# A change to a kernel

A Trainium2 kernel in raw Bass for eight cores. Each change is traced through the code before it is run; then its result is given, and at the end why.

## The inputs

From the reference program:

~~~python
D_MODEL = 4096
BATCH = 4
SEQ = 2048
DEPTH = 1
SGU_WIDTH = D_MODEL
SGU_GROUPS = 16
SGU_GROUP_DIM = SGU_WIDTH // SGU_GROUPS
CHUNK = 128
DIFF_HEADS = 16
DIFF_HEAD_DIM = D_MODEL // (2 * DIFF_HEADS)
DIFF_V_DIM = 2 * DIFF_HEAD_DIM
DIFF_QK_WIDTH = DIFF_HEADS * 2 * DIFF_HEAD_DIM
DIFF_WIDTH = DIFF_HEADS * DIFF_V_DIM
Q_BLOCK = 128
D_FF = 11008
CONV_WIDTH = 3
EPS = 1e-6
NEG_INF = -1e30
IN_SPLITS = (SGU_WIDTH, SGU_WIDTH, DIFF_QK_WIDTH, DIFF_QK_WIDTH, DIFF_WIDTH, SGU_WIDTH, DIFF_WIDTH)
IN_WIDTH = sum(IN_SPLITS)
kernel_name = "hybrid_sgu_diffattn_convffn_adaln"
def setup_inputs(seed: int = 0) -> dict:
    key = jax.random.key(seed)
    ks = jax.random.split(key, 24)
    L, D, F = DEPTH, D_MODEL, D_FF
    nrm = lambda k, shape, s: jax.random.normal(k, shape, jnp.float32) * s
    return {
        "x": nrm(ks[0], (BATCH, SEQ, D), 1.0),
        "c": nrm(ks[1], (BATCH, D), 1.0),
        "w_ada": nrm(ks[2], (L, D, 6 * D), 0.5 * D ** -0.5),
        "b_ada": nrm(ks[3], (L, 6 * D), 0.02),
        "norm1_g": 1.0 + nrm(ks[4], (L, D), 0.02),
        "norm2_g": 1.0 + nrm(ks[5], (L, D), 0.02),
        "w_in": nrm(ks[6], (L, D, IN_WIDTH), D ** -0.5),
        "sgu_norm_g": 1.0 + nrm(ks[7], (L, SGU_WIDTH), 0.02),
        "w_spatial": nrm(ks[8], (L, SGU_GROUPS, CHUNK, CHUNK), CHUNK ** -0.5),
        "b_spatial": 1.0 + nrm(ks[9], (L, SGU_GROUPS, CHUNK), 0.02),
        "q_norm_g": 1.0 + nrm(ks[10], (L, DIFF_HEAD_DIM), 0.02),
        "k_norm_g": 1.0 + nrm(ks[11], (L, DIFF_HEAD_DIM), 0.02),
        "lambda_q1": nrm(ks[12], (L, DIFF_HEAD_DIM), 0.1),
        "lambda_k1": nrm(ks[13], (L, DIFF_HEAD_DIM), 0.1),
        "lambda_q2": nrm(ks[14], (L, DIFF_HEAD_DIM), 0.1),
        "lambda_k2": nrm(ks[15], (L, DIFF_HEAD_DIM), 0.1),
        "subln_g": 1.0 + nrm(ks[16], (L, DIFF_V_DIM), 0.02),
        "w_out": nrm(ks[17], (L, D, D), D ** -0.5),
        "w_ff_up": nrm(ks[18], (L, D, 2 * F), D ** -0.5),
        "conv_w": nrm(ks[19], (L, CONV_WIDTH, 2 * F), CONV_WIDTH ** -0.5),
        "conv_b": nrm(ks[20], (L, 2 * F), 0.02),
        "w_ff_down": nrm(ks[21], (L, F, D), F ** -0.5),
    }
~~~

## The kernel

This version passes the check below. Parts that the changes do not touch are left out, as marked.

~~~python
import math
from contextlib import ExitStack
import numpy as np
import concourse.bass as bass
import concourse.mybir as mybir
from concourse.bass_utils import run_bass_kernel_spmd
F32 = mybir.dt.float32
BF16 = mybir.dt.bfloat16
I32 = mybir.dt.int32
AF = mybir.ActivationFunctionType
ALU = mybir.AluOpType
AX = mybir.AxisListType
EPS = 1e-6
NEG = -30000.0
M0 = 8.0
LAMBDA_INIT = 0.8 - 0.6 * math.exp(-0.3 * 0)
AW = 53208
class Role:
    def __init__(self, c, r):
        S = c.S
        self.r = r
        self.halo = 2 if r else 0
        self.tL = c.MA - 2 if r else 0
        self.tE = S if r else c.MA
        self.sp = (self.tL // 128) * 128
        self.nctx = self.tE
        self.nl = self.tE - self.tL
        self.nout = self.nl - self.halo
        self.lo = self.tL - self.sp
        self.nLh = self.nctx - self.sp
        self.nN = self.sp
        self.nkb = (self.nctx + 127) // 128
        self.chunks = list(range(self.sp // 128, self.nkb))
        self.kp = [min(128, self.nctx - 128 * b) for b in range(self.nkb)]
class Cfg:
    def __init__(self, D=4096, H=16, S=2048, F=11008, B=4, MA=1122):
        self.D, self.H, self.S, self.F, self.B, self.MA = D, H, S, F, B, MA
        self.FC = D // 128
        self.NB = S // 128
        self.FFC = F // 128
        assert D == 256 * H and F % 256 == 0
        self.roles = [Role(self, 0), Role(self, 1)]
        self.NLM = max(r.nl for r in self.roles)
        self.NOM = max(r.nout for r in self.roles)
        o = {}
        n = 0
        for name, w in [("cT", self.FC), ("bada", 6 * self.FC), ("n1g", self.FC), ("n2g", self.FC),
                        ("sgug", self.FC), ("qg", 1), ("kg", 1), ("lam", 4), ("subg", 2),
                        ("convw", 3 * 2 * self.FFC), ("convb", 2 * self.FFC), ("eps", 1),
                        ("bt", self.H * self.NB), ("tri", 128), ("idf", 128)]:
            o[name] = (n, w)
            n += w
        self.coff = o
        self.NCST = n
        self.narrow = [2.0 ** (-8.0 * (h + 1) / H) * 128 > 45.0 for h in range(H)]
class Sem:
    def __init__(self, h, name):
        self.h, self.name, self.count = h, name, 0
class Buf:
    __slots__ = ("name", "last_w", "readers")
    def __init__(self, name, after=()):
        self.name, self.last_w, self.readers = name, None, {}
        for b in after:
            for o in list(b.readers.values()) + ([b.last_w] if b.last_w is not None else []):
                key = ("dma", o.idx) if o.is_dma else o.eng
                p = self.readers.get(key)
                if p is None or p.idx < o.idx:
                    self.readers[key] = o
class Op:
    __slots__ = ("eng", "fns", "deps", "sem", "val", "needs_sig", "is_dma", "idx")
class SemPool:
    def __init__(self, nc, stack):
        self.nc, self.stack, self.h = nc, stack, []
    def get(self, i):
        while len(self.h) <= i:
            self.h.append(self.stack.enter_context(self.nc.semaphore(f"s{len(self.h)}")))
        return self.h[i]
class Prog:
    ENG = ("pe", "act", "dve", "pool", "sp")
    def __init__(self, pool):
        self.pool_ = pool
        self.nsem = 0
        self.q = {e: [] for e in self.ENG}
        self.nops = 0
    def sem(self, name):
        s = Sem(self.pool_.get(self.nsem), name + "_" + str(self.nsem))
        self.nsem += 1
        return s
    def op(self, eng, fns, reads=(), writes=(), dsem=None, deps=(), acc=False):
        if callable(fns):
            fns = [fns]
        o = Op()
        o.eng, o.fns, o.is_dma = eng, fns, dsem is not None
        o.sem = o.val = None
        o.needs_sig = False
        o.idx = self.nops
        self.nops += 1
        dd = {}
        for d in deps:
            if d is not None:
                dd[id(d)] = d
        for b in reads:
            if b.last_w is not None:
                dd[id(b.last_w)] = b.last_w
        for b in writes:
            if b.last_w is not None and not (acc and b.last_w.eng == eng and not b.last_w.is_dma):
                dd[id(b.last_w)] = b.last_w
            for r in b.readers.values():
                if not (r.eng == "pe" and eng == "pe" and not r.is_dma):
                    dd[id(r)] = r
        o.deps = list(dd.values())
        for d in o.deps:
            d.needs_sig = True
        key = ("dma", o.idx) if o.is_dma else eng
        for b in reads:
            b.readers[key] = o
        for b in writes:
            b.last_w = o
            b.readers = {}
        if o.is_dma:
            o.sem = dsem
            dsem.count += 16 * len(fns)
            o.val = dsem.count
            o.needs_sig = True
        self.q[eng].append(o)
        return o
# ... lines 127 to 161 left out
class Arena:
    def __init__(self, ap, start, end, after=()):
        self.ap, self.top, self.end, self.after = ap, start, end, list(after)
        self.bufs = []
    def alloc(self, shape, dt):
        n = 1
        for s in shape[1:]:
            n *= s
        words = n if dt == F32 else (n + 1) // 2
        off = self.top
        self.top += words
        assert self.top <= self.end, f"arena overflow {self.top} > {self.end}"
        v = self.ap[0:shape[0], off:off + words]
        if dt != F32:
            v = v.bitcast(dt)[:, 0:n]
        if len(shape) == 3:
            v = v.rearrange("p (a b) -> p a b", a=shape[1])
        elif len(shape) == 4:
            v = v.rearrange("p (a b c) -> p a b c", a=shape[1], b=shape[2])
        return v
    def buf(self, name):
        b = Buf(name, self.after)
        self.bufs.append(b)
        return b
    def fits(self, words):
        return self.top + words <= self.end
class Ring:
    def __init__(self, P, A, name, n, shape, dt, with_sem=True):
        self.v = [A.alloc(shape, dt) for _ in range(n)]
        self.b = [A.buf(f"{name}{i}") for i in range(n)]
        self.s = [P.sem(f"{name}{i}") for i in range(n)] if with_sem else None
        self.n, self.i = n, 0
    def next(self):
        k = self.i % self.n
        self.i += 1
        return k
def even(n, mx):
    k = (n + mx - 1) // mx
    out, t = [], 0
    for i in range(k):
        w = (n - t + (k - i) - 1) // (k - i)
        out.append((t, w))
        t += w
    return out
def emit(P, c, R, T):
    D, H, S, F, FC, NB, FFC = c.D, c.H, c.S, c.F, c.FC, c.NB, c.FFC
    nl, nout, halo, lo, nLh, nN, nctx = R.nl, R.nout, R.halo, R.lo, R.nLh, R.nN, R.nctx
    chunks, nkb, kpart, tL = R.chunks, R.nkb, R.kp, R.tL
    NCH = len(chunks)
    arena, pb = T.arena, T.pb
    Bpb = [Buf(f"pb{i}") for i in range(8)]
    fcv = lambda ap: ap.rearrange("(fc p) t -> p fc t", p=128)
    SCALE = 128.0 ** -0.5
    r0 = R.r == 0
    SW = 2700
    SA = Arena(arena, 0, SW)
# ... lines 218 to 223 left out
    rvA = SA.alloc([128, NCH], F32); BrvA = Buf("rvA")
    sst = SA.alloc([128, NCH], F32); sst2 = SA.alloc([128, NCH], F32)
    ssq = SA.alloc([128, NCH, D // 256], F32); Bssq = Buf("ssq")
    wsum = SA.alloc([128, 2 * FFC], F32); Bwsum = Buf("wsum")
    mskt = SA.alloc([128, 256], BF16); Bmsk = Buf("msk")
    cst = SA.alloc([128, c.NCST], F32); Bcst = Buf("cst")
    WW = max(FC * 128, 4096)
    HLW = max(FC * nLh // 2, 16384)
    W0 = SW
    HL0 = SW + 3 * WW
    Z0 = HL0 + HLW
    STG = 5440
    ZN1 = AW - STG
    assert nN * FC // 2 <= ZN1 - Z0
    def cc(name, i=0, w=1):
        o, _ = c.coff[name]
        return cst[:, o + i:o + i + w]
# ... lines 241 to 243 left out
    epsc = cc("eps")
    P.op("sp", [lambda e: e.dma_start(out=cst, in_=T.cst_d)], writes=[Bcst], dsem=P.sem("cst"))
    P.op("sp", [lambda e: e.dma_start(out=mskt, in_=T.msk_d)], writes=[Bmsk], dsem=P.sem("msk"))
    P.op("dve", lambda e: e.memset(ones_f, 1.0), writes=[Bones])
    P.op("dve", lambda e: e.memset(ones_b, 1.0), writes=[Bones])
    P.op("dve", lambda e: e.memset(ssq, 0.0), writes=[Bssq])
    P.op("act", lambda e: e.activation(out=csil, in_=cc("cT", 0, FC), func=AF.Silu), reads=[Bcst], writes=[Bsil])
    PW = 512 if r0 else 256
    NPW = D // PW
    wslot, wbufs, wsem = {}, {}, {}
    for k in range(3):
        wslot[k] = arena[:, W0 + k * WW:W0 + k * WW + FC * 128].bitcast(BF16).rearrange("p (a b) -> p a b", a=FC)
        wbufs[k] = [Buf(f"w{k}")]
        wsem[k] = P.sem(f"w{k}")
    if r0:
        for k, a, bb in (("A", W0, wbufs[0] + wbufs[1]), ("B", Z0, [Buf("wB")])):
            wslot[k] = arena[:, a:a + FC * 256].bitcast(BF16).rearrange("p (a b) -> p a b", a=FC)
            wbufs[k] = bb
            wsem[k] = P.sem(f"w{k}")
    class WStream:
        def __init__(self):
            self.specs, self.slots, self.issued, self.pos, self.enabled = [], [], 0, 0, {0, 1, 2, "A"}
        def add(self, w_ap, c0, slots, w=256):
            n = len(self.specs)
            self.specs.append((w_ap, c0, w))
            self.slots.append(slots[self.nadd % len(slots)])
            self.nadd += 1
            return n
        def prefetch(self):
            while self.issued < len(self.specs):
                j = self.issued
                k = self.slots[j]
                if k not in self.enabled:
                    return
                for q in self.slots[self.pos:j]:
                    if any(b in wbufs[k] for b in wbufs[q]):
                        return
                w_ap, c0, w = self.specs[j]
                src = w_ap.rearrange("(kc p) c -> p kc c", p=128)[:, :, c0:c0 + w]
                P.op("pool", lambda e, k=k, src=src: e.dma_start(out=wslot[k], in_=src), writes=wbufs[k], dsem=wsem[k])
                self.issued += 1
        def take(self, i, pos=None):
            self.pos = i if pos is None else pos
            self.prefetch()
            assert self.issued > i
            k = self.slots[i]
            return wslot[k], list(wbufs[k])
    WS = WStream()
    WS.nadd = 0
    OU, OVA, OQ, OK_, OVB, OGA, OGB = [i * D for i in range(7)]
    NPV = D // 256
    wid = {}
    wide = ("A", "B") if r0 else (0, 1, 2)
    for name, off in (("vA", OVA), ("u", OU), ("K", OK_), ("V", OVB)):
        for p in range(NPW):
            wid[name, p] = WS.add(T.w_in, off + p * PW, wide, PW)
    if r0:
        WS.nadd = 0
    for p in range(NPV):
        wid["Q", p] = WS.add(T.w_in, OQ + p * 256, (2, 0, 1) if r0 else (0, 1, 2))
    WS.nadd = 0
    for h in range(H):
        wid["gA", h] = WS.add(T.w_in, OGA + h * 256, (0, 1))
        wid["gB", h] = WS.add(T.w_in, OGB + h * 256, (0, 1))
    WS.nadd = 0
    for p in range(NPV):
        wid["o", p] = WS.add(T.w_out, p * 256, (0, 1) if r0 else (0, 1, 3))
    WS.nadd = 0
    for q in range(F // 256):
        wid["ug", q] = WS.add(T.w_up, q * 256, (0, 1, 3))
        wid["uv", q] = WS.add(T.w_up, F + q * 256, (0, 1, 3))
    wslot[3] = wslot[2]
    wbufs[3] = [Buf("w3")]
    wsem[3] = wsem[2]
    bg = []
    def bg_pop(n=1):
        for _ in range(n):
            if bg:
                bg.pop(0)()
    pending = []
    def flush_pending(full=False):
        for _ in range(len(pending)):
            pending.pop(0)()
        while full and pending:
            pending.pop(0)()
    rr = {}
    def rot(name, banks):
        k = rr.get(name, 0)
        rr[name] = k + 1
        return banks[k % len(banks)]
    hist = []
    def mm_group(psap, pairs, reads, bank):
        n = len(pairs)
        fns = [(lambda e, l=l, r=r, i=i: e.matmul(psap, lhsT=l, rhs=r, start=(i == 0), stop=(i == n - 1)))
               for i, (l, r) in enumerate(pairs)]
        o = P.op("pe", fns, reads=reads, writes=[Bpb[bank]], acc=True)
        hist.append(o)
        return o
    P.op("dve", lambda e: e.tensor_tensor(out=lp, in0=cc("lam", 0, 2), in1=cc("lam", 2, 2), op=ALU.mult), reads=[Bcst], writes=[Blam])
    P.op("pe", lambda e: e.matmul(pb[5][:, 0:2], lhsT=ones_f, rhs=lp, start=True, stop=True), reads=[Blam, Bones], writes=[Bpb[5]])
    P.op("act", lambda e: e.activation(out=le, in_=pb[5][:, 0:2], func=AF.Exp), reads=[Bpb[5]], writes=[Blam])
    P.op("dve", lambda e: e.tensor_tensor(out=lt, in0=le[:, 1:2], in1=le[:, 0:1], op=ALU.subtract), reads=[Blam], writes=[Blam])
    P.op("dve", lambda e: e.tensor_scalar_add(out=neglam, in0=lt, scalar1=-LAMBDA_INIT), reads=[Blam], writes=[Blam])
    P.op("dve", lambda e: e.tensor_scalar_mul(out=subc, in0=cc("subg", 0, 2), scalar1=1.0 - LAMBDA_INIT), reads=[Bcst], writes=[Blam])
    P.op("dve", lambda e: e.tensor_tensor(out=wsum, in0=cc("convw", 0, 2 * FFC), in1=cc("convw", 2 * FFC, 2 * FFC), op=ALU.add), reads=[Bcst], writes=[Bwsum])
    P.op("dve", lambda e: e.tensor_tensor(out=wsum, in0=wsum, in1=cc("convw", 4 * FFC, 2 * FFC), op=ALU.add), reads=[Bcst], writes=[Bwsum])
    GB = [0, 1, 2, 3, 7]
    PCS = [(0, FC // 2), (FC // 2, FC * 3 // 4), (FC * 3 // 4, FC)]
    piece = lambda fc: sum(fc >= z for a, z in PCS[:-1])
    hL = arena[:, HL0:HL0 + FC * nLh // 2].bitcast(BF16).rearrange("p (a b) -> p a b", a=FC)
    tilesL = even(nLh, 384)
    BhT = [[Buf(f"hL{i}{q}") for q in range(3)] for i in range(len(tilesL))]
    BhL = [b for x in BhT for b in x]
    hLr = lambda a, b, hs=(0, 1, 2): [BhT[i][q] for i, (t0, tw) in enumerate(tilesL) if t0 < b and t0 + tw > a for q in hs]
    Zn = Arena(arena, Z0, ZN1)
    Zs = Arena(arena, ZN1, AW)
    GW = min(2048, D // 2)
    ad0 = Ring(P, Zn, "ad0", 4, [128, GW], F32)
    acc0 = Ring(P, Zn, "acc0", 1, [128, GW], F32, with_sem=False)
    rsL = Zn.alloc([128, nLh], F32)
    BrsL = [Zn.buf(f"rsL{i}") for i in range(len(tilesL))]
    tilesN = even(nN, 384) if nN else []
    XW = max(w for _, w in tilesL + tilesN)
    xin = Ring(P, Zs, "xin", 10, [128, XW], F32)
    rsN = Zs.alloc([128, max(nN, 1)], F32)
    xuse, xnext = [], [0]
    def x_issue(upto):
        while xnext[0] <= min(upto, len(xuse) - 1):
            i = xnext[0]
            fc, a, tw = xuse[i]
            k = i % xin.n
            P.op("sp", lambda e, k=k, fc=fc, a=a, tw=tw: e.dma_start(out=xin.v[k][:, 0:tw], in_=T.xT[fc * 128:(fc + 1) * 128, a:a + tw]),
                 writes=[xin.b[k]], dsem=xin.s[k])
            xnext[0] += 1
    def x_take(i):
        x_issue(i + xin.n - 2)
        return i % xin.n
    BrsN = [Zs.buf(f"rsN{i}") for i in range(len(tilesN))]
    def ada_units(ring, acc, cols, paced=False, eng="dve"):
        units = []
        todo = [(c0, gw, kc) for c0, gw in cols for kc in range(FC)]
        state = {"issued": 0}
        prev = []
        def issue(upto):
            while state["issued"] <= min(upto, len(todo) - 1):
                c0, gw, kc = todo[state["issued"]]
                k = ring.next()
                P.op("sp", lambda e, k=k, c0=c0, kc=kc, gw=gw: e.dma_start(out=ring.v[k][:, 0:gw], in_=T.w_ada[kc * 128:(kc + 1) * 128, c0:c0 + gw]), writes=[ring.b[k]], dsem=ring.s[k],
                     deps=hist[-3:-2] if paced else ())
                state["issued"] += 1
        for i, (c0, gw, kc) in enumerate(todo):
            def unit(i=i, c0=c0, gw=gw, kc=kc):
                issue(i + ring.n - 1)
                k = i % ring.n
                if kc == 0:
                    acc.next()
                a = (acc.i - 1) % acc.n
                if kc == 0:
                    while prev:
                        prev.pop(0)()
                    P.op(eng, lambda e: e.tensor_scalar(out=acc.v[a][:, 0:gw], in0=ring.v[k][:, 0:gw], scalar1=csil[:, kc:kc + 1], scalar2=None, op0=ALU.mult),
                         reads=[ring.b[k], Bsil], writes=[acc.b[a]])
                else:
                    P.op(eng, lambda e: e.scalar_tensor_tensor(out=acc.v[a][:, 0:gw], in0=ring.v[k][:, 0:gw], scalar=csil[:, kc:kc + 1], in1=acc.v[a][:, 0:gw],
                                                                 op0=ALU.mult, op1=ALU.add), reads=[ring.b[k], Bsil], writes=[acc.b[a]])
                if kc == FC - 1:
                    def fin():
                        j0 = c0 // 128
                        P.op("pe", [(lambda e, l=l: e.matmul(pb[6][:, j0 + l:j0 + l + 1], lhsT=acc.v[a][:, l * 128:(l + 1) * 128], rhs=ones_f[:, 0:1],
                                                             start=True, stop=True)) for l in range(gw // 128)],
                             reads=[acc.b[a], Bones], writes=[Bpb[6]], acc=True)
                    prev.append(fin)
            units.append(unit)
            if kc == FC - 1:
                units.append(lambda: None)
        def last():
            while prev:
                prev.pop(0)()
        units.append(last)
        return units
    def rsqrt(eng_out, src, n, reads, writes):
        P.op("act", lambda e: e.activation(out=eng_out, in_=src, func=AF.Ln, bias=epsc, scale=1.0 / n), reads=reads + [Bcst], writes=writes)
        P.op("act", lambda e: e.activation(out=eng_out, in_=eng_out, func=AF.Exp, scale=-0.5), writes=writes)
    late = []
    def stat_units(rs, Brs, tiles, t00):
        units = []
        for ti, (t0, tw) in enumerate(tiles):
            for fc in range(FC):
                def unit(ti=ti, t0=t0, tw=tw, fc=fc, ix=len(xuse)):
                    k = x_take(ix)
                    if fc == 0:
                        P.op("act", lambda e: e.activation(out=rs[:, t0:t0 + tw], in_=xin.v[k][:, 0:tw], func=AF.Square), reads=[xin.b[k]], writes=[Brs[ti]])
                    else:
                        P.op("act", lambda e: e.activation(out=xin.v[k][:, 0:tw], in_=xin.v[k][:, 0:tw], func=AF.Square), writes=[xin.b[k]])
                        P.op("pool", lambda e: e.tensor_tensor(out=rs[:, t0:t0 + tw], in0=rs[:, t0:t0 + tw], in1=xin.v[k][:, 0:tw], op=ALU.add),
                             reads=[xin.b[k]], writes=[Brs[ti]])
                units.append(unit)
                xuse.append((fc, t00 + t0, tw))
            def fin(ti=ti, t0=t0, tw=tw):
                bk = rot("st", [4, 5])
                P.op("pe", lambda e: e.matmul(pb[bk][:, 0:tw], lhsT=ones_f, rhs=rs[:, t0:t0 + tw], start=True, stop=True),
                     reads=[Brs[ti], Bones], writes=[Bpb[bk]])
                rsqrt(rs[:, t0:t0 + tw], pb[bk][:, 0:tw], D, [Bpb[bk]], [Brs[ti]])
            late.append((len(units) + 2, fin))
            if ti == len(tiles) - 1:
                units += [lambda: None, lambda: None]
            while late and (late[0][0] <= len(units) or ti == len(tiles) - 1):
                n, f = late.pop(0)
                units.insert(min(n, len(units)), f)
        return units
    def fill_units(hv, Bh, rs, Brs, tiles, t00, fcs):
        units = []
        hold = []
        for ti, (t0, tw) in enumerate(tiles):
            for fc in fcs:
                def unit(ti=ti, t0=t0, tw=tw, fc=fc, ix=len(xuse)):
                    k = x_take(ix)
                    xv = xin.v[k][:, 0:tw]
                    P.op("dve", lambda e: e.scalar_tensor_tensor(out=xv, in0=xv, scalar=s1c[:, fc:fc + 1], in1=rs[:, t0:t0 + tw], op0=ALU.mult, op1=ALU.mult),
                         reads=[Brs[ti], Bmod[piece(fc)]], writes=[xin.b[k]])
                    while hold:
                        hold.pop(0)()
                    hold.append(lambda: P.op("act", lambda e: e.activation(out=hv[:, fc, t0:t0 + tw], in_=xv, func=AF.Identity, bias=shift1(fc), scale=1.0),
                                             reads=[xin.b[k], Bmod[piece(fc)]], writes=[Bh[ti][piece(fc)]], acc=True))
                units.append(unit)
                xuse.append((fc, t00 + t0, tw))
            def flush():
                while hold:
                    hold.pop(0)()
            units.append(flush)
        return units
    def interleave(ua, us, z=None):
        na, ns = len(ua), len(us)
        z = z or na
        for i in range(na):
            ua[i]()
            for q in us[min(i, z) * ns // z:min(i + 1, z) * ns // z]:
                q()
    def pcols(a, z):
        w = (z - a) * 128
        return [(off + a * 128 + g, min(GW, w)) for off in (D, 0) for g in range(0, w, min(GW, w))]
    hcols = [pcols(a, z) for a, z in PCS]
    ua = ada_units(ad0, acc0, sum(hcols, []))
    cuts = [0] + [sum(len(c) for c in hcols[:i + 1]) * (FC + 1) + 1 for i in range(2)] + [len(ua)]
    us = stat_units(rsL, BrsL, tilesL, R.sp)
    uf = [fill_units(hL, BhT, rsL, BrsL, tilesL, R.sp, range(a, z)) for a, z in PCS]
    def mod1(q):
        a, z = PCS[q]
        P.op("dve", lambda e: e.tensor_tensor(out=modT[:, a:z], in0=pb[6][:, a:z], in1=cc("bada", a, z - a), op=ALU.add),
             reads=[Bpb[6], Bcst], writes=[Bmod[q]])
        P.op("dve", lambda e: e.tensor_tensor(out=modT[:, FC + a:FC + z], in0=pb[6][:, FC + a:FC + z], in1=cc("bada", FC + a, z - a), op=ALU.add),
             reads=[Bpb[6], Bcst], writes=[Bmod[q]], acc=True)
        P.op("dve", lambda e: e.scalar_tensor_tensor(out=s1c[:, a:z], in0=modT[:, FC + a:FC + z], scalar=1.0, in1=cc("n1g", a, z - a),
                                                     op0=ALU.add, op1=ALU.mult), reads=[Bcst], writes=[Bmod[q]])
    PB0 = [0, 1, 2, 3, 7, 4]
    NH = min(6, NCH)
    KH = PCS[1][1]
    def first_part(ci):
        wv, wb = WS.take(wid["vA", 0])
        b = chunks[ci]
        t0, M, bk = b * 128 - R.sp, kpart[b], PB0[ci]
        P.op("pe", [(lambda e, kc=kc: e.matmul(pb[bk][0:M, 0:PW], lhsT=hL[:, kc, t0:t0 + M], rhs=wv[:, kc, :], start=(kc == 0), stop=False)) for kc in range(KH)],
             reads=wb + hLr(t0, t0 + M, (0, 1)), writes=[Bpb[bk]], acc=True)
    interleave(ua[:cuts[1]], us, cuts[1] - 1)
    mod1(0)
    WS.prefetch()
    interleave(ua[cuts[1]:cuts[2]], uf[0])
    mod1(1)
    u3 = ua[cuts[2]:]
    n3 = len(u3) * 3 // 5
    interleave(u3[:n3], uf[1])
    n4 = len(u3) - n3
    for i, u in enumerate(u3[n3:]):
        u()
        for ci in range(i * NH // n4, (i + 1) * NH // n4):
            first_part(ci)
    if r0:
        wbufs["B"][0] = Buf("wB", ad0.b)
        WS.enabled.add("B")
        WS.prefetch()
    mod1(2)
    for u in uf[2]:
        u()
    ZnA = Arena(arena, Z0, ZN1, Zn.bufs)
    if nN:
        hN = ZnA.alloc([128, FC, nN], BF16)
        BhN = [ZnA.buf(f"hN{i}") for i in range(len(tilesN))]
        bg += stat_units(rsN, BrsN, tilesN, 0) + fill_units(hN, [[b, b, b] for b in BhN], rsN, BrsN, tilesN, 0, range(FC))
    def hblk(b):
        t0 = b * 128
        if t0 < R.sp:
            return hN, t0, [BhN[i] for i, (a, w) in enumerate(tilesN) if a < t0 + 128 and a + w > t0]
        return hL, t0 - R.sp, hLr(t0 - R.sp, t0 - R.sp + 128)
    DW = {}
    def store(key, out, in_, b, sem, eng="sp"):
        DW.setdefault(key, []).append(P.op(eng, lambda e: e.dma_start(out=out, in_=in_), reads=[b], dsem=sem))
    adW = min(1024 if r0 else 512, D)
    adcols = [(g, adW) for g in range(2 * D, 6 * D, adW)]
    if r0:
        ZnT = Arena(arena, ZN1 - 4 * adW - 4 * PW // 2, ZN1, Zn.bufs)
        stgA = Ring(P, ZnT, "stgA", 3, [128, PW], BF16)
        ad1 = Ring(P, ZnT, "ad1", 4, [128, adW], F32)
    else:
        stgA = Ring(P, Zs, "stgA", 3, [128, PW], BF16)
    junkA = ZnT if r0 else Zs
    junk = junkA.alloc([128, PW], BF16)
    Bjunk = junkA.buf("junk")
    def proj_arena():
        A = Arena(arena, ZN1, AW, Zs.bufs)
        acc1 = Ring(P, A, "acc1", 1, [128, adW], F32, with_sem=False)
        ad = ad1 if r0 else Ring(P, A, "ad1", 4, [128, adW], F32)
        bg.extend(ada_units(ad, acc1, adcols, True))
        stg = Ring(P, A, "stg", 3, [128, 512], BF16)
        sqb = Ring(P, A, "sqb", 2, [128, 512], BF16, with_sem=False)
        rq = Ring(P, A, "rq", 2 if r0 else 3, [128, 512], F32, with_sem=False)
        return A, stg, sqb, rq
    nl_tiles = even(nl, 512)
    HP = PW // 256
    slow = 1.0 if r0 else 0.4
    cols = {"u": 2 * NPV * nl * slow, "K": 2 * NPV * nctx, "V": NPW * nkb * PW, "Q": 2 * NPV * nl * slow}
    if r0:
        cols["vA"] = (NPW - 1) * NCH * PW
    tot = sum(cols.values())
    bgc = [0, 0, 0]
    def bg_pace(w):
        bgc[0] += w
        want = int(bgc[0] * bgc[1] * 1.05 / tot) + 1
        while bgc[2] < want and bg:
            bg_pop()
            bgc[2] += 1
# ... lines 574 to 577 left out
    for p in range(NPW):
        wv, wb = WS.take(wid["vA", p])
        for ci, b in enumerate(chunks):
            hv, t0, Bh = hblk(b)
            M = kpart[b]
            if p == 0 and ci < NH:
                bk = PB0[ci]
                P.op("pe", [(lambda e, kc=kc, t0=t0, M=M, bk=bk, hv=hv, wv=wv: e.matmul(pb[bk][0:M, 0:PW], lhsT=hv[:, kc, t0:t0 + M], rhs=wv[:, kc, :], start=False, stop=(kc == FC - 1)))
                            for kc in range(KH, FC)], reads=wb + Bh, writes=[Bpb[bk]], acc=True)
            else:
                bk = rot("g", GB)
                mm_group(pb[bk][0:M, 0:PW], [(hv[:, kc, t0:t0 + M], wv[:, kc, :]) for kc in range(FC)], wb + Bh, bk)
            k = stgA.next()
            sv = stgA.v[k][0:M, :]
            P.op("act", lambda e, sv=sv, bk=bk, M=M: e.activation(out=sv, in_=pb[bk][0:M, 0:PW], func=AF.Gelu), reads=[Bpb[bk]], writes=[stgA.b[k]])
            P.op("act", lambda e, sv=sv, ci=ci, p=p, M=M: e.activation(out=junk[0:M, 0:PW], in_=sv, func=AF.Square, accum_out=ssq[0:M, ci, p:p + 1]),
                 reads=[stgA.b[k]], writes=[Bjunk, Bssq])
            for q in range(HP):
                DW.setdefault(("vA", p * HP + q), [])
            o = P.op("act", lambda e, ci=ci, p=p, M=M, sv=sv: e.dma_start(out=T.vA_s[ci * 128:ci * 128 + M, p * PW:(p + 1) * PW], in_=sv), reads=[stgA.b[k]], dsem=stgA.s[k])
            for q in range(HP):
                DW["vA", p * HP + q].append(o)
# ... lines 600 to 604 left out
    if not r0:
        while bg:
            bg_pop()
    P.op("dve", lambda e: e.tensor_reduce(out=sst, in_=ssq, axis=AX.X, op=ALU.add), reads=[Bssq], writes=[BrvA])
    P.op("act", lambda e: e.activation(out=sst2, in_=sst, func=AF.Sqrt, bias=epsc, scale=1.0 / D), reads=[BrvA, Bcst], writes=[BrvA])
    P.op("dve", lambda e: e.reciprocal(out=rvA, in_=sst2), reads=[BrvA], writes=[BrvA])
    if not r0:
        Zs2, stg, sqb, rq = proj_arena()
        bgc[1] = len(bg)
    for p in range(NPW):
        wv, wb = WS.take(wid["u", p])
        for l in range(2 * HP):
            g = 2 * HP * p + l
            for (t0, tw) in nl_tiles:
                bk = rot("g", GB)
                mm_group(pb[bk][:, 0:tw], [(wv[:, kc, l * 128:(l + 1) * 128], hL[:, kc, lo + t0:lo + t0 + tw]) for kc in range(FC)],
                         wb + hLr(lo + t0, lo + t0 + tw), bk)
                k = stg.next()
                P.op("act", lambda e, k=k, bk=bk, tw=tw: e.activation(out=stg.v[k][:, 0:tw], in_=pb[bk][:, 0:tw], func=AF.Gelu), reads=[Bpb[bk]], writes=[stg.b[k]])
                store(("u", g // 2), T.uT_s[g * 128:(g + 1) * 128, t0:t0 + tw], stg.v[k][:, 0:tw], stg.b[k], stg.s[k], "act")
                bg_pace(tw * slow)
    def epi_qk(key, gname, bk, tw, dst):
        a = sqb.next()
        P.op("act", lambda e: e.activation(out=sqb.v[a][:, 0:tw], in_=pb[bk][:, 0:tw], func=AF.Square), reads=[Bpb[bk]], writes=[sqb.b[a]])
        def rest():
            xb = rot("st", [4, 5])
            P.op("pe", lambda e: e.matmul(pb[xb][:, 0:tw], lhsT=ones_b, rhs=sqb.v[a][:, 0:tw], start=True, stop=True),
                 reads=[sqb.b[a], Bones], writes=[Bpb[xb]])
            r = rq.next()
            rsqrt(rq.v[r][:, 0:tw], pb[xb][:, 0:tw], 128, [Bpb[xb]], [rq.b[r]])
            k = stg.next()
            P.op("dve", lambda e: e.scalar_tensor_tensor(out=stg.v[k][:, 0:tw], in0=pb[bk][:, 0:tw], scalar=cc(gname), in1=rq.v[r][:, 0:tw],
                                                         op0=ALU.mult, op1=ALU.mult), reads=[Bpb[bk], rq.b[r], Bcst], writes=[stg.b[k]])
            pending.append(lambda: store(key, dst, stg.v[k][:, 0:tw], stg.b[k], stg.s[k], "act"))
        pending.append(rest)
    for p in range(NPW):
        wv, wb = WS.take(wid["K", p])
        for l in range(2 * HP):
            g = 2 * HP * p + l
# ... lines 644 to 651 left out
    for p in range(NPW):
        wv, wb = WS.take(wid["V", p])
        for b in range(nkb):
            hv, t0, Bh = hblk(b)
            M = kpart[b]
# ... lines 657 to 668 left out
    def halloc(shape, dt, name):
        n = 1
        for s in shape[1:]:
            n *= s
        w = n if dt == F32 else (n + 1) // 2
        for A in fit:
            if A.fits(w):
                return A.alloc(shape, dt), A.buf(name)
        assert False, ("no room", name, w, [(A.top, A.end) for A in fit])
    def halloc2(n, shape, dt, name):
        z = [halloc(shape, dt, f"{name}{i}") for i in range(n)]
        return [a for a, _ in z], [b for _, b in z]
    fit[:] = [ZnH]
    VST = 260
# ... lines 683 to 698 left out
    def load_kvq(h):
        k = h % 2
        P.op("sp", [lambda e: e.dma_start(out=hk[k], in_=hrow(T.kT_s, h)[:, :, 0:nctx])], writes=[Bhk[k]], dsem=s_hk[k], deps=DW["K", h])
        P.op("sp", [lambda e: e.dma_start(out=hq[k], in_=hrow(T.qT_s, h)[:, :, 0:nl])], writes=[Bhq[k]], dsem=s_hq[k], deps=DW["Q", h])
        fns = [lambda e: e.dma_start(out=hv_[k][:, 0:nfull, 0:256], in_=T.vB_s[0:nfull * 128, :].rearrange("(kb p) c -> p kb c", p=128)[:, :, h * 256:(h + 1) * 256])]
        if nfull < nkb:
            fns.append(lambda e: e.dma_start(out=hv_[k][0:kpart[-1], nfull, 0:256], in_=T.vB_s[nfull * 128:nctx, h * 256:(h + 1) * 256]))
        P.op("sp", fns, writes=[Bhv[k]], dsem=s_hv[k], deps=DW["V", h])
    def load_sgu(h):
        P.op("sp", [lambda e: e.dma_start(out=hu, in_=hrow(T.uT_s, h)[:, :, 0:nl])], writes=[Bhu], dsem=s_hu, deps=DW["u", h])
        fns = [lambda e: e.dma_start(out=hva[:, 0:nfA, :], in_=T.vA_s[0:nfA * 128, :].rearrange("(kb p) c -> p kb c", p=128)[:, :, h * 256:(h + 1) * 256])]
        if nfA < NCH:
            fns.append(lambda e: e.dma_start(out=hva[0:kpart[-1], nfA, :], in_=T.vA_s[nfA * 128:nfA * 128 + kpart[-1], h * 256:(h + 1) * 256]))
        P.op("sp", fns, writes=[Bhva], dsem=s_hva, deps=DW["vA", h])
        P.op("sp", [lambda e: e.dma_start(out=hws, in_=T.ws_d[h]), lambda e: e.dma_start(out=hbs, in_=T.bs_d[h])],
             writes=[Bhws, Bhbs], dsem=s_hws)
# ... lines 715 to 734 left out
    W3H.after = list(wbufs[2])
# ... lines 736 to 738 left out
        ZnH.after = ZnH.after + ZnT.bufs
# ... lines 740 to 767 left out
    def nx(name, n):
        k = cnt[name] % n
        cnt[name] += 1
        return k
    def qk(h, q0, q1, kb):
# ... lines 773 to 775 left out
        W = q1 - qs
# ... lines 777 to 791 left out
        for a, z, ix in segs:
# ... lines 793 to 811 left out
    def attn_epi(h, b, a, z):
        M = z - a
# ... lines 814 to 826 left out
    def tail(h):
        k = h % 2
        out = []
        def t0_():
            P.op("act", lambda e: e.activation(out=srh[k], in_=sqh[k], func=AF.Sqrt, bias=epsc, scale=1.0 / 256), reads=[Bsqh[k], Bcst], writes=[Bsrh[k]])
            P.op("dve", lambda e: e.reciprocal(out=srh[k], in_=srh[k]), writes=[Bsrh[k]])
            P.op("dve", lambda e: e.tensor_tensor(out=wsm, in0=hws, in1=cc("tri", 0, 128), op=ALU.mult), reads=[Bhws, Bcst], writes=[Bwsm])
            for ci in range(NCH):
                P.op("dve", lambda e, ci=ci: e.tensor_scalar_mul(out=wsj[ci], in0=wsm, scalar1=rvA[:, ci:ci + 1]), reads=[Bwsm, BrvA], writes=[Bwsj[ci]])
        out.append(t0_)
        for (q0, q1) in qtiles:
            def sc(q0=q0, q1=q1):
                for b in range(q0 // 128, (q1 + 127) // 128):
                    j, M = k * nblk + b - b0, min(q1, b * 128 + 128) - max(q0, b * 128)
                    P.op("dve", lambda e, j=j, M=M, b=b: e.tensor_scalar_mul(out=ob[j][0:M, :], in0=ob[j][0:M, :], scalar1=srh[k][0:M, b - b0:b - b0 + 1]),
                         reads=[Bsrh[k]], writes=[Bob[j]])
# ... lines 843 to 886 left out
        for (q0, q1) in qtiles:
            def tr(q0=q0, q1=q1):
                W = q1 - q0
# ... lines 890 to 912 left out
    CK = 8 if FC % 8 == 0 else FC
# ... lines 914 to 941 left out
    def load_y(h):
        b = Buf(f"yT{h}", BhL)
        ByT[h] = b
        P.op("sp", [lambda e: e.dma_start(out=yT[:, 2 * h:2 * h + 2, :], in_=hrow(T.yT_s, h)[:, :, 0:nl])], writes=[b], dsem=P.sem(f"yT{h}"), deps=DW["y", h])
# ... lines 946 to 981 left out
    OB = [2, 3, 4, 5, 6, 7, 0, 1]
    og = [(p, l, ti) for p in range(NPV) for l in range(2) for ti in range(len(nl_tiles))]
    NF = min(6, len(og), 4 * len(nl_tiles))
    obank = {}
    def out_mm(i, c0, c1):
        p, l, ti = og[i]
        t0, tw = nl_tiles[ti]
        wv, wb = WS.take(wid["o", p], wid["o", 0] if i < NF else None)
        if c0 == 0:
            obank[i] = rot("o", OB)
        bk = obank[i]
        P.op("pe", [(lambda e, kc=kc: e.matmul(pb[bk][:, 0:tw], lhsT=wv[:, kc, l * 128:(l + 1) * 128], rhs=yT[:, kc, t0:t0 + tw],
                                               start=(kc == 0), stop=(kc == FC - 1))) for kc in range(c0, c1)],
             reads=wb + [b for b in ByT[c0 // 2:(c1 + 1) // 2]], writes=[Bpb[bk]], acc=True)
        return bk
# ... lines 997 to 1005 left out
    assert all(b is not None for b in ByT)
    hb = Zn.bufs + Zs2.bufs + ZnH.bufs + ZsH.bufs + (ZnT.bufs if r0 else [])
    A3 = Arena(arena, W0 + 2 * WW, W0 + 3 * WW, W3H.bufs + wbufs[2])
    AZ = Arena(arena, Z0, AW, hb)
# ... lines 1010 to 1013 left out
        wbufs[3] = [Buf("w3o", A3.after)]
# ... lines 1015 to 1022 left out
    def xo_load(i):
        if i >= len(og):
            return
        p, l, ti = og[i]
        t0, tw = nl_tiles[ti]
        k = i % 3
        cg = 2 * p + l
        P.op("sp", lambda e: e.dma_start(out=xo[k][:, 0:tw], in_=T.xT[cg * 128:(cg + 1) * 128, tL + t0:tL + t0 + tw]), writes=[Bxo[k]], dsem=s_xo[k])
# ... lines 1031 to 1033 left out
        t0, tw = nl_tiles[ti]
# ... lines 1035 to 1048 left out
    for i, (p, l, ti) in enumerate(og):
        out_group(i, p, l, ti)
    P.op("dve", lambda e: e.tensor_copy(out=h2[:, :, nl:nl + 1], in_=modT[:, 3 * FC:4 * FC].rearrange("p (a b) -> p a b", b=1)), reads=[Bmod[-1]], writes=[Bh2[-1]])
    AH = Arena(arena, HL0, Z0, ByT + BhL)
    NA = nout + 2
# ... lines 1054 to 1061 left out
    for (t0, tw) in nl_tiles:
# ... lines 1063 to 1068 left out
        wbufs[3] = [Buf("w3u", A3.bufs)]
        WS.enabled.add(3)
    cw = lambda jj, ch: cc("convw", jj * 2 * FFC + ch)
    ut = even(nl + 1, 512)
    def conv(src, dst, Bs, Bd, ch, i):
        P.op("dve", lambda e: e.tensor_scalar(out=dst, in0=src[:, 0:nout], scalar1=cw(0, ch), scalar2=cbp[:, i:i + 1], op0=ALU.mult, op1=ALU.add),
             reads=[Bs, Bcst, Bcbp[i]], writes=[Bd])
        P.op("dve", lambda e: e.scalar_tensor_tensor(out=dst, in0=src[:, 1:nout + 1], scalar=cw(1, ch), in1=dst, op0=ALU.mult, op1=ALU.add),
             reads=[Bs, Bcst], writes=[Bd])
        P.op("dve", lambda e: e.scalar_tensor_tensor(out=dst, in0=src[:, 2:nout + 2], scalar=cw(2, ch), in1=dst, op0=ALU.mult, op1=ALU.add),
             reads=[Bs, Bcst], writes=[Bd])
    aw = nout // 2
    acts, Bact = {}, {}
    outs = []
    def act_load(a, kc, m, af, eng="sp"):
        v = arena[:, a:a + m * aw].bitcast(BF16).rearrange("p (a b) -> p a b", a=m)
        b = Buf(f"act{kc}", af)
        P.op(eng, [lambda e: e.dma_start(out=v, in_=T.actT_s.rearrange("(kc p) t -> p kc t", p=128)[:, kc:kc + m, 0:nout])],
             writes=[b], dsem=P.sem(f"ac{kc}"), deps=[o for j in range(kc, kc + m) for o in DW["act", j]])
        for j in range(m):
            acts[kc + j] = v[:, j, :]
            Bact[kc + j] = b
# ... lines 1091 to 1124 left out
    DS = Arena(arena, 6 * FC, SW, Sbufs)
    xd = Ring(P, DS, "xd", 3, [128, tdm], F32)
    KG = 4
    DWS = Arena(arena, W0 + 2 * WW, W0 + 3 * WW, wbufs[3])
# ... lines 1129 to 1141 left out
    def wd_issue(upto):
        while dis[0] <= min(upto, len(dspec) - 1):
            cg, k0 = dspec[dis[0]]
            k = dis[0] % wd.n
            m = min(KG, FFC - k0)
            src = T.w_down.rearrange("(kc p) c -> p kc c", p=128)[:, k0:k0 + m, cg * 256:(cg + 1) * 256]
            P.op("pool", lambda e, k=k, m=m, src=src: e.dma_start(out=wd.v[k][:, 0:m, :], in_=src), writes=[wd.b[k]], dsem=wd.s[k])
            dis[0] += 1
# ... lines 1150 to 1163 left out
    def xd_load(i):
        if i >= len(ev):
            return
        cg, l, ti = ev[i]
        t0, tw = td[ti]
        r = (2 * cg + l) * 128
        k = i % xd.n
        P.op("act", lambda e: e.dma_start(out=xd.v[k][:, 0:tw], in_=T.x1T_s[r:r + 128, halo + t0:halo + t0 + tw]), writes=[xd.b[k]], dsem=xd.s[k], deps=DW["x1"])
# ... lines 1172 to 1213 left out
def build(c):
    D, H, S, F = c.D, c.H, c.S, c.F
    nc = bass.Bass("TRN2", target_bir_lowering=False)
    T = Tens()
    dt_in = lambda n, s, d=F32: nc.dram_tensor(n, s, d, kind="ExternalInput").ap()
    scr = lambda n, s, d=BF16: nc.dram_tensor(n, s, d, kind="Internal").ap()
    T.role = dt_in("role", [1, 16], I32)
    T.xT = dt_in("xT", [D, S])
    T.cst_d = dt_in("cst", [128, c.NCST])
    T.msk_d = dt_in("msk", [128, 256], BF16)
    T.ws_d = dt_in("ws", [H, 128, 128])
    T.bs_d = dt_in("bs", [H, 128, 128])
    T.w_ada = dt_in("w_ada", [D, 6 * D])
    T.w_in = dt_in("w_in", [D, 7 * D])
    T.w_out = dt_in("w_out", [D, D])
    T.w_up = dt_in("w_up", [D, 2 * F])
    T.w_down = dt_in("w_down", [F, D])
    T.outT = nc.dram_tensor("outT", [D, c.NOM], F32, kind="ExternalOutput").ap()
    T.kT_s = scr("kT_s", [D, S]); T.vB_s = scr("vB_s", [S, D]); T.qT_s = scr("qT_s", [D, c.NLM])
    T.uT_s = scr("uT_s", [D, c.NLM]); T.vA_s = scr("vA_s", [S, D]); T.yT_s = scr("yT_s", [D, c.NLM])
    T.x1T_s = scr("x1T_s", [D, c.NLM], F32); T.actT_s = scr("actT_s", [F, c.NOM])
    with ExitStack() as st:
        T.arena = st.enter_context(nc.sbuf_tensor("arena", [128, AW], F32))[:, :]
        T.pb = [st.enter_context(nc.psum_tensor(f"pb{i}", [128, 512], F32)) for i in range(8)]
        pool = SemPool(nc, st)
        s_role = st.enter_context(nc.semaphore("s_role"))
        rt = T.arena[0:1, 0:16].bitcast(I32)
        progs = []
        for R in c.roles:
            P = Prog(pool)
            emit(P, c, R, T)
            progs.append(P)
        def both(eng, e):
            e.wait_ge(s_role, 16)
            r = e.value_load(rt[0:1, 0:1])
            with e.If(r > 0):
                progs[1].replay(eng, e)
            with e.Else():
                progs[0].replay(eng, e)
        with nc.Block() as block:
            @block.tensor
            def _(e):
                both("pe", e)
            @block.scalar
            def _(e):
                both("act", e)
            @block.vector
            def _(e):
                both("dve", e)
            @block.gpsimd
            def _(e):
                both("pool", e)
            @block.sync
            def _(e):
                e.dma_start(out=rt, in_=T.role).then_inc(s_role, 16)
                both("sp", e)
    return nc
def host_inputs(c, inp, core):
    b, half = core // 2, core % 2
    D, H = c.D, c.H
    f32 = np.float32
    xT = np.ascontiguousarray(inp["x"][b].T)
    colT = lambda v: np.ascontiguousarray(np.asarray(v, f32).reshape(-1, 128).T)
    cst = np.zeros((128, c.NCST), f32)
    def put(name, arr):
        o, w = c.coff[name]
        arr = np.asarray(arr, f32)
        assert arr.shape == (128, w), (name, arr.shape, w)
        cst[:, o:o + w] = arr
# ... lines 1283 to 1307 left out
    bs = np.asarray(inp["b_spatial"][0], f32)
# ... lines 1309 to 1316 left out
def assemble(c, results):
    out = np.zeros((c.B, c.S, c.D), np.float32)
    for core, r in enumerate(results):
        b, half = core // 2, core % 2
        if half:
            out[b, c.MA:, :] = r["outT"][:, 0:c.S - c.MA].T
        else:
            out[b, 0:c.MA, :] = r["outT"][:, 0:c.MA].T
    return out
_NC_CACHE = {}
def kernel(**inputs):
    c = Cfg()
    inp = {k: np.asarray(v) for k, v in inputs.items()}
    if "nc" not in _NC_CACHE:
        _NC_CACHE["nc"] = build(c)
    nc = _NC_CACHE["nc"]
    in_maps = [host_inputs(c, inp, core) for core in range(8)]
    res = run_bass_kernel_spmd(nc, in_maps, core_ids=list(range(8)))
    return assemble(c, res.results)
~~~

## The check

Each version is built for the chip and then run in the instruction-level simulator with its race detector on. The run must end, and the outputs must be finite and agree with the reference within bounds. A version can fail by a data race, a semaphore race, a deadlock, NaN or inf, wrong values, a read of memory that it has not written, or a refusal by the build. The simulator fills memory that was never written with NaN and refuses most reads of bytes that still belong to an earlier tile.

## Change 1, to the kernel above

~~~diff
--- before.py
+++ after.py
@@ -352,6 +352,10 @@
     piece = lambda fc: sum(fc >= z for a, z in PCS[:-1])
     hL = arena[:, HL0:HL0 + FC * nLh // 2].bitcast(BF16).rearrange("p (a b) -> p a b", a=FC)
     tilesL = even(nLh, 384)
+    RA = FC // 4
+    resb = [[Buf(f"xr{j}{i}") for i in range(len(tilesL))] for j in range(RA)]
+    resv = [arena[:, HL0 + (FC // 2) * nLh // 2 + j * nLh:HL0 + (FC // 2) * nLh // 2 + (j + 1) * nLh] for j in range(RA)]
+    resh = sum(resb, [])
     BhT = [[Buf(f"hL{i}{q}") for q in range(3)] for i in range(len(tilesL))]
     BhL = [b for x in BhT for b in x]
     hLr = lambda a, b, hs=(0, 1, 2): [BhT[i][q] for i, (t0, tw) in enumerate(tilesL) if t0 < b and t0 + tw > a for q in hs]
@@ -362,6 +366,13 @@
     acc0 = Ring(P, Zn, "acc0", 1, [128, GW], F32, with_sem=False)
     rsL = Zn.alloc([128, nLh], F32)
     BrsL = [Zn.buf(f"rsL{i}") for i in range(len(tilesL))]
+    W2 = Arena(arena, W0 + 2 * WW, W0 + 3 * WW)
+    for A in (W2, Zn):
+        while len(resv) < FC // 2 and A.fits(nLh):
+            resv.append(A.alloc([128, nLh], F32))
+            resb.append([A.buf(f"xr{len(resb)}{i}") for i in range(len(tilesL))])
+    NRES = len(resv)
+    WS.enabled.discard(2)
     tilesN = even(nN, 384) if nN else []
     XW = max(w for _, w in tilesL + tilesN)
     xin = Ring(P, Zs, "xin", 10, [128, XW], F32)
@@ -370,10 +381,10 @@
     def x_issue(upto):
         while xnext[0] <= min(upto, len(xuse) - 1):
             i = xnext[0]
-            fc, a, tw = xuse[i]
+            fc, a, tw, dst, db = xuse[i]
             k = i % xin.n
-            P.op("sp", lambda e, k=k, fc=fc, a=a, tw=tw: e.dma_start(out=xin.v[k][:, 0:tw], in_=T.xT[fc * 128:(fc + 1) * 128, a:a + tw]),
-                 writes=[xin.b[k]], dsem=xin.s[k])
+            P.op("sp", lambda e, k=k, fc=fc, a=a, tw=tw, dst=dst: e.dma_start(out=xin.v[k][:, 0:tw] if dst is None else dst, in_=T.xT[fc * 128:(fc + 1) * 128, a:a + tw]),
+                 writes=[xin.b[k]] + db, dsem=xin.s[k])
             xnext[0] += 1
     def x_take(i):
         x_issue(i + xin.n - 2)
@@ -425,20 +436,23 @@
         P.op("act", lambda e: e.activation(out=eng_out, in_=src, func=AF.Ln, bias=epsc, scale=1.0 / n), reads=reads + [Bcst], writes=writes)
         P.op("act", lambda e: e.activation(out=eng_out, in_=eng_out, func=AF.Exp, scale=-0.5), writes=writes)
     late = []
-    def stat_units(rs, Brs, tiles, t00):
+    def stat_units(rs, Brs, tiles, t00, keep=0):
         units = []
         for ti, (t0, tw) in enumerate(tiles):
             for fc in range(FC):
-                def unit(ti=ti, t0=t0, tw=tw, fc=fc, ix=len(xuse)):
+                res = resv[fc][:, t0:t0 + tw] if fc < keep else None
+                rb = [resb[fc][ti]] if fc < keep else []
+                def unit(ti=ti, t0=t0, tw=tw, fc=fc, ix=len(xuse), res=res, rb=rb):
                     k = x_take(ix)
+                    src = xin.v[k][:, 0:tw] if res is None else res
                     if fc == 0:
-                        P.op("act", lambda e: e.activation(out=rs[:, t0:t0 + tw], in_=xin.v[k][:, 0:tw], func=AF.Square), reads=[xin.b[k]], writes=[Brs[ti]])
+                        P.op("act", lambda e: e.activation(out=rs[:, t0:t0 + tw], in_=src, func=AF.Square), reads=[xin.b[k]] + rb, writes=[Brs[ti]])
                     else:
-                        P.op("act", lambda e: e.activation(out=xin.v[k][:, 0:tw], in_=xin.v[k][:, 0:tw], func=AF.Square), writes=[xin.b[k]])
+                        P.op("act", lambda e: e.activation(out=xin.v[k][:, 0:tw], in_=src, func=AF.Square), reads=rb, writes=[xin.b[k]])
                         P.op("pool", lambda e: e.tensor_tensor(out=rs[:, t0:t0 + tw], in0=rs[:, t0:t0 + tw], in1=xin.v[k][:, 0:tw], op=ALU.add),
                              reads=[xin.b[k]], writes=[Brs[ti]])
                 units.append(unit)
-                xuse.append((fc, t00 + t0, tw))
+                xuse.append((fc, t00 + t0, tw, res, rb))
             def fin(ti=ti, t0=t0, tw=tw):
                 bk = rot("st", [4, 5])
                 P.op("pe", lambda e: e.matmul(pb[bk][:, 0:tw], lhsT=ones_f, rhs=rs[:, t0:t0 + tw], start=True, stop=True),
@@ -451,22 +465,27 @@
                 n, f = late.pop(0)
                 units.insert(min(n, len(units)), f)
         return units
-    def fill_units(hv, Bh, rs, Brs, tiles, t00, fcs):
+    def fill_units(hv, Bh, rs, Brs, tiles, t00, fcs, keep=0):
         units = []
         hold = []
         for ti, (t0, tw) in enumerate(tiles):
             for fc in fcs:
                 def unit(ti=ti, t0=t0, tw=tw, fc=fc, ix=len(xuse)):
-                    k = x_take(ix)
-                    xv = xin.v[k][:, 0:tw]
+                    if fc < keep:
+                        x_issue(ix + xin.n - 2)
+                        xv, xb = resv[fc][:, t0:t0 + tw], resb[fc][ti]
+                    else:
+                        k = x_take(ix)
+                        xv, xb = xin.v[k][:, 0:tw], xin.b[k]
                     P.op("dve", lambda e: e.scalar_tensor_tensor(out=xv, in0=xv, scalar=s1c[:, fc:fc + 1], in1=rs[:, t0:t0 + tw], op0=ALU.mult, op1=ALU.mult),
-                         reads=[Brs[ti], Bmod[piece(fc)]], writes=[xin.b[k]])
+                         reads=[Brs[ti], Bmod[piece(fc)]], writes=[xb])
                     while hold:
                         hold.pop(0)()
                     hold.append(lambda: P.op("act", lambda e: e.activation(out=hv[:, fc, t0:t0 + tw], in_=xv, func=AF.Identity, bias=shift1(fc), scale=1.0),
-                                             reads=[xin.b[k], Bmod[piece(fc)]], writes=[Bh[ti][piece(fc)]], acc=True))
+                                             reads=[xb, Bmod[piece(fc)]], writes=[Bh[ti][piece(fc)]], acc=True))
                 units.append(unit)
-                xuse.append((fc, t00 + t0, tw))
+                if fc >= keep:
+                    xuse.append((fc, t00 + t0, tw, None, []))
             def flush():
                 while hold:
                     hold.pop(0)()
@@ -485,8 +504,8 @@
     hcols = [pcols(a, z) for a, z in PCS]
     ua = ada_units(ad0, acc0, sum(hcols, []))
     cuts = [0] + [sum(len(c) for c in hcols[:i + 1]) * (FC + 1) + 1 for i in range(2)] + [len(ua)]
-    us = stat_units(rsL, BrsL, tilesL, R.sp)
-    uf = [fill_units(hL, BhT, rsL, BrsL, tilesL, R.sp, range(a, z)) for a, z in PCS]
+    us = stat_units(rsL, BrsL, tilesL, R.sp, NRES)
+    uf = [fill_units(hL, BhT, rsL, BrsL, tilesL, R.sp, range(a, z), NRES) for a, z in PCS]
     def mod1(q):
         a, z = PCS[q]
         P.op("dve", lambda e: e.tensor_tensor(out=modT[:, a:z], in0=pb[6][:, a:z], in1=cc("bada", a, z - a), op=ALU.add),
@@ -508,6 +527,12 @@
     mod1(0)
     WS.prefetch()
     interleave(ua[cuts[1]:cuts[2]], uf[0])
+    for bs in BhT:
+        for q in (1, 2):
+            bs[q].__init__(bs[q].name, resh)
+    wbufs[2][0] = Buf("w2", W2.bufs)
+    WS.enabled.add(2)
+    WS.prefetch()
     mod1(1)
     u3 = ua[cuts[2]:]
     n3 = len(u3) * 3 // 5
~~~

### Trace

**Step 1. Hunks in order.**
- Hunk 1: `RA`, `resb`, `resv`, `resh`: RA fp32 row blocks laid over the second half of `hL`, one Buf per tile.
- Hunk 2: `W2` arena over weight slot 2. More residents come from `W2` and `Zn`. `NRES` is set, and slot 2 is removed from `WS.enabled`.
- Hunk 3: `x_issue` takes 5-tuples, with an optional destination `dst` and extra Bufs `db`, still on `xin.s[k]`.
- Hunk 4: `stat_units(keep)` squares from the resident when `fc < keep`.
- Hunk 5: `fill_units(keep)` works in place on residents and appends no `xuse` entry for them.
- Hunk 6: the L calls pass `NRES`.
- Hunk 7: after `uf[0]`, the piece 1 and 2 `BhT` Bufs are re-initialised from `resh`, `wbufs[2][0]` is replaced, and slot 2 is enabled and prefetched.

**Step 2. Sizes.** FC = 32 and WW = 4096, so W0 = 2700 and HL0 = 14988.
- Role 0: nLh = 1122, HLW = 17952, Z0 = 32940, `tilesL` three of 374.
- Role 1: sp = 1024, nLh = 1024, HLW = 16384, Z0 = 31372, tiles 342, 341, 341.
- ZN1 = 47768 for both.

The `hL` residents start at HL0 + 16*nLh//2, which is HL0 + 8*nLh, and eight of them end at HL0 + 16*nLh. In role 0 that is HL0 + 17952, the exact end of HLW. In role 1 it is HL0 + 16384, also exact.

**Step 3. Does the while loop overflow or overlap?** `W2` has 4096 words. Role 0 fits 3 × 1122 = 3366. Role 1 fits 4 × 1024 = 4096, and `fits` allows equality. Zn already holds 4 × 2048 + 2048 + nLh.
- Role 0: 11362 of 14828 words are used, leaving 3466, so 3 × 1122 = 3366 fit (400 bytes spare). NRES = 8 + 3 + 3 = 14.
- Role 1: 11264 of 16396 are used, leaving 5132. Only four more are needed to reach 16, so NRES = 16.

`alloc` follows `fits` with the same word count, so the assertion holds. Every resident fc is below 16, inside piece 0.

**Step 4. Does `uf[0]` overwrite residents it still needs?** It writes `hv[:, fc, ...]` for fc 0..15. In words that is HL0 + fc*nLh/2, ending at HL0 + 8*nLh, where the residents begin. There is no overlap. Slots 0 and 1, and "A" (W0..W0+8192), stop at the start of `W2`.

**Step 5. Load and statistics, first trips.** Entry 0 (fc 0, tile 0) goes to slot k = 0. The DMA writes `resv[0]`, with `writes=[xin.b[0]] + db`. The Square has `reads=[xin.b[k]] + rb`, so it waits for that DMA and leaves an ACT reader on both Bufs.
Entry 1: Square reads `resv[1]` and writes the scratch `xin.v[1]`, with `reads=rb, writes=[xin.b[k]]`. Pool then adds `xin.v[1]`. ACT writes all tw columns before Pool reads, so no unwritten slot bytes are read although no DMA filled the slot.
Entry 11 reuses slot 1. Its DMA writes `xin.b[1]` and so waits for Pool's reader and ACT's write. ACT's next scratch write waits for that DMA, which puts it after Pool's old read.
Entry 20 (fc 20) has `res` None and `rb` empty, which gives the old form. The last, entry 95, is the same.
The lambda binds `dst=dst`, and `src` is local to each unit call, so nothing binds late.

**Step 6. Can the wait on `xin.s[k]` become ambiguous?** The fill's DVE op depends on the resident's last writer, an early DMA on `xin.s[k]`, while later DMAs share that semaphore. The Trainium skill's page on DMA warns that two DMAs in flight on one semaphore can fill each other's count. Here entry i+10 waits, through `xin.b[k]`, for the ACT op that itself waited for entry i's full value. The two are never in flight together, so the old threshold is crossed only by its own increments. The resident also has an ACT reader ordered after that DMA.

**Step 7. Does the lookahead survive entries that are not appended?** Resident fill units in tile 0 take ix = 96 and call `x_issue(ix + xin.n - 2)`, up to 104. Entry 104 uses slot 4, last used by statistic entry 94, already emitted.
Role 0, tile 0: fc 14 and 15 append entries 96 and 97, and tile 1's residents have ix = 98. Entry 106 then takes slot 6, whose user 96 has had its ACT op emitted, because `flush` ends each tile. Tile 2 ends at entry 101 and `uf[1]` starts at 102.
Role 1 appends nothing in `uf[0]`, so `uf[1]` starts at 96. Build order and execution order of `uf` agree. The N calls keep `keep=0` and still append 5-tuples.

**Step 8. Resident fill.** DVE runs `scalar_tensor_tensor(out=xv, in0=xv, ...)` with `writes=[xb]`. It waits for the loading DMA and for the ACT Square. The held ACT op has `reads=[xb, Bmod[...]]`, a wait on DVE. `xb` is `resb[fc][ti]`, the same Buf used at load. Each (fc, ti) with fc < NRES was loaded in `us`, which the first interleave drains fully. Operands are SBUF fp32, the same kind as the former `xin` views.

**Step 9. Handover of the upper half of `hL`.** `uf[1]` writes fc 16..23 over residents 0..3, crossing columns of every tile. The new line `bs[q].__init__(bs[q].name, resh)` gives each tile's piece 1 and 2 Buf the accessors of all eight `hL` residents in all tiles. `resh` was summed before the W2 and Zn additions, so it holds exactly those.
Is anything unemitted at that point? The interleave covers all of `uf[0]`, its last `flush` included, so every DVE and ACT accessor is recorded.
The first ACT write with `acc=True` skips only a same-engine `last_w`; the `readers` loop still adds DVE and ACT. It then clears the readers, and later ACT writes sit behind it; the skill gives ScalarE's queue as strict FIFO. Piece 2's Bufs keep their own copied list until their first write.
No earlier operation touched q = 1 or 2, so the reset erases no history. Object identity is kept, so `BhL` and `hLr` return the same Bufs. `first_part` comes after `uf[1]` and reads pieces 0 and 1 with real writers.

**Step 10. Handover of slot 2.** Could the first `WS.prefetch()` load slot 2 over residents? `enabled.discard(2)` precedes it, and `if k not in self.enabled: return` stops role 1 at spec 2. Role 0 loads "A" and stops at "B". After `uf[0]`, `Buf("w2", W2.bufs)` carries every `W2` accessor, and assigning element 0 keeps the list object. `W3H.after = list(wbufs[2])` runs later. Slot 3's Buf belongs to later phases, with its `after` lists set there.
The Pool DMA waits only on operations emitted before it, so it makes no cycle.

**Step 11. Later owners of Zn.** `A.buf` appends to `Zn.bufs`. `ZnA` and `ZnT` are created after all fills with `Zn.bufs`, so `hN`, `stgA` and `ad1` wait for the Zn residents. Slot "B" spans Z0..Z0+8192, exactly `ad0`, below the residents, so `Buf("wB", ad0.b)` stays sufficient.

**Step 12. Hidden parts.** `replay` is left out, so how waits are emitted or merged cannot be read. The change adds dependencies only of kinds already used, and adds no semaphore.

**Step 13. Weighing.** The riskiest new access is the `uf[1]` write into `hL` over residents 0..3; `bs[q].__init__(bs[q].name, resh)` closes it. Slot 2's early load is next, closed by `discard(2)` and `Buf("w2", W2.bufs)`. No fault was found on the printed lines, and the arithmetic on the values is unchanged. The forecast is that the version should pass.

Verdict before the run: it passes the check (chance of passing: 90 in 100).

### Result

The version passed the check.

## Why change 1 passed

A near version failed with a data race:

~~~text
RaceCondition: Single-core race (core 0)
READ(arena) without proper synchronization with prior op WRITE(arena) that updates s4 to 16, but this READ only waited on s4 >= 0. The prior op is SDMA packets on SWDGE queue 0 (qPoolDynamic) engines 0,1,2,3,4,5,6,7,8,9,10,11,12,13,14,15 (#2 on engine 0).
Prior Instruction I-145661 :  PL DMACopy out=[dt.bfloat16@arena_set+21784:[[106416, 128], [256, 32], [1, 256]]] in=[dt.float32@w_in_set+4608:[[28672, 128], [3670016, 32], [1, 256]]] queue=qPoolDynamic mode=Copy oob_is_err=True cce_op=AluOpType.bypass single_packet=False ant_dge_precooked=False  update:S[s4]+=16
[cut]
~~~

From that version to this one:

~~~diff
--- before.py
+++ after.py
@@ -357,5 +357,5 @@
     resv = [arena[:, HL0 + (FC // 2) * nLh // 2 + j * nLh:HL0 + (FC // 2) * nLh // 2 + (j + 1) * nLh] for j in range(RA)]
     resh = sum(resb, [])
-    BhT = [[Buf(f"hL{i}{q}", resh if q else []) for q in range(3)] for i in range(len(tilesL))]
+    BhT = [[Buf(f"hL{i}{q}") for q in range(3)] for i in range(len(tilesL))]
     BhL = [b for x in BhT for b in x]
     hLr = lambda a, b, hs=(0, 1, 2): [BhT[i][q] for i, (t0, tw) in enumerate(tilesL) if t0 < b and t0 + tw > a for q in hs]
@@ -373,5 +373,5 @@
             resb.append([A.buf(f"xr{len(resb)}{i}") for i in range(len(tilesL))])
     NRES = len(resv)
-    wbufs[2][0] = Buf("w2", W2.bufs)
+    WS.enabled.discard(2)
     tilesN = even(nN, 384) if nN else []
     XW = max(w for _, w in tilesL + tilesN)
@@ -528,4 +528,10 @@
     WS.prefetch()
     interleave(ua[cuts[1]:cuts[2]], uf[0])
+    for bs in BhT:
+        for q in (1, 2):
+            bs[q].__init__(bs[q].name, resh)
+    wbufs[2][0] = Buf("w2", W2.bufs)
+    WS.enabled.add(2)
+    WS.prefetch()
     mod1(1)
     u3 = ua[cuts[2]:]
~~~

The easiest place to break is the handover of weight slot 2 from resident x tiles to weights. The deciding rule is in the code: `Buf.__init__` copies the readers and last writer of `after` at construction, so later accesses to those Bufs are not seen.

The near version ran `wbufs[2][0] = Buf("w2", W2.bufs)` straight after allocation, when those Bufs had no history, and left slot 2 enabled. The first `WS.prefetch()` then issued a load that waited for no resident access.

The message fits. bf16 offset 21784 is word 10892 = 2700 + 2 × 4096, the start of slot 2. Column 4608 = 4096 + 2 × 256 is the third `vA` piece of the 256-wide role, and s4 is the fifth semaphore made, `w2`. The READ is not named. It is likely a resident read of `uf[0]`, emitted after that load and with no dependency on it.

Here `WS.enabled.discard(2)` holds the load back. `Buf("w2", W2.bufs)` is built after `interleave(ua[cuts[1]:cuts[2]], uf[0])`, when the last DVE and ACT accessors are recorded.

`bs[q].__init__(bs[q].name, resh)` repairs the same empty snapshot for the upper half of `hL`. The message shows only the slot 2 race; an `hL` race in the near version is not run.

The trace in hindsight. The forecast was right. Step 10 decided it for slot 2: `discard(2)` precedes the first prefetch, and the new Buf is built after `uf[0]`. Step 9 did the same for `hL`. Step 13 put `hL` first as riskiest and slot 2 next, while the near run failed at slot 2; both were closed with the right lines. Recounted: 100 words spare in role 0, NRES 14 and 16, entries 96 to 101 in role 0's `uf[0]`. Step 12 rested on the left-out `replay`; the pass settles that doubt for the simulator only. A run on a chip is not run.

To carry over. When a region is lent to temporary data and its next owner's tracking object copies the old accessors at construction, check that it is built after the last temporary access is emitted, and that no prefetch can issue the next owner's load before then.
